# A change to a kernel

A Trainium2 kernel in Tile. Each change is traced through the code before it is run; then its result is given, and at the end why.

## The inputs

From the reference program:

~~~python
D_MODEL = 2048
BATCH = 1
SEQ = 512
DEPTH = 1
DEC_BATCH = 8
DEC_SEQ = 1
PAST_LEN = 4096
PAGE_SIZE = 128
D_A = D_MODEL // 2
HEAD = 64
H_A = D_A // HEAD
LORA_W = 64
LORA_A = 64
D_B = D_MODEL // 2
CONV_K = 31
PLE_DIM = 256
SHIFT_W = 3 * D_A + LORA_W + LORA_A
N_IN = SHIFT_W + D_A + 2 * D_B + D_B + 2 * D_MODEL
RMS_EPS = 1e-6
LN_EPS = 1e-5
GN_EPS = 64e-5
kernel_name = 'rwkv7_conformer_gated_hybrid_step'
_first_inputs = setup_inputs
_narrow_inputs = setup_inputs
~~~

The reference program's inputs, by name, type and shape:

~~~text
x_prompt: float32 [1, 512, 2048]
x_sample: float32 [8, 1, 2048]
state_shift: float32 [1, 8, 3200]
state_wkv: float32 [1, 8, 16, 64, 64]
state_conv: float32 [1, 8, 30, 1024]
p_prompt: float32 [1, 1, 512, 256]
p_sample: float32 [1, 8, 1, 256]
norm_g: float32 [1, 2048]
w_in: float32 [1, 2048, 11392]
shift_mu: float32 [1, 3200]
w0: float32 [1, 1024]
w_lora_b: float32 [1, 64, 1024]
a0: float32 [1, 1024]
a_lora_b: float32 [1, 64, 1024]
k_k: float32 [1, 1024]
k_a: float32 [1, 1024]
r_k: float32 [1, 16, 64]
lnx_g: float32 [1, 1024]
lnx_b: float32 [1, 1024]
w_proj_a: float32 [1, 1024, 2048]
conv_w: float32 [1, 31, 1024]
conv_b: float32 [1, 1024]
cln_g: float32 [1, 1024]
cln_b: float32 [1, 1024]
w_proj_b: float32 [1, 1024, 2048]
w_out: float32 [1, 2048, 2048]
w_ple: float32 [1, 256, 2048]
w_ple_gate: float32 [1, 2048, 2048]
final_g: float32 [2048]
~~~

## The kernel

This version passes the check below.

~~~python
import math
from contextlib import ExitStack
import numpy as np
import concourse.bass as bass
import concourse.tile as tile
from concourse import mybir
F32 = mybir.dt.float32
F32R = mybir.dt.float32r
AF = mybir.ActivationFunctionType
ALU = mybir.AluOpType
AX = mybir.AxisListType
PSUM = bass.MemoryType.PSUM
DRAM = bass.MemoryType.DRAM
P = 128
T = 520
NPR = 512
NS = 8
HF = T // 2
KD = 16
NCH = 8
CDEC = math.exp(-0.5)
RMS_EPS = 1e-6
LN_EPS = 1e-5
GN_EPS = 64e-5
O_MU, O_W0, O_A0, O_KK, O_KA, O_RK, O_LG, O_LB = 0, 25, 33, 41, 49, 57, 65, 73
O_CW, O_CB, O_CG, O_CBB, O_NG, O_FG, N_PRM = 81, 329, 337, 345, 353, 369, 385
C_ID, C_CEN, C_BD, C_ONE, C_GM, C_RM, C_TT, N_CST = 0, 128, 256, 384, 512, 640, 1152, 1408
M_R, M_K, M_V, M_L, M_GA, M_GLA, M_GLB, M_GB, M_SA, M_SB = 0, 8, 16, 24, 25, 33, 41, 49, 57, 73
TILES = [M_L]
for _p in range(8):
    TILES += [M_K + _p, M_R + _p, M_V + _p, M_GA + _p, M_GLB + _p, M_GLA + _p, M_GB + _p]
    TILES += [M_SA + 2 * _p + _i for _i in range(2)]
TILES += [M_SA + _i for _i in range(16, 32)]
def body(nc, tc, a):
    with ExitStack() as es:
        es.enter_context(tc.manual_schedule(engines={mybir.EngineType.PE}))
        pool = lambda name, **k: es.enter_context(tc.tile_pool(name=name, **k))
        cp = pool("cp", bufs=1)
        wp = pool("wp", bufs=3)
        xp = pool("xp", bufs=2 * KD)
        pm = pool("pm", bufs=2, space=PSUM)
        pa = pool("pa", bufs=4, space=PSUM)
        dr = pool("dr", bufs=1, space=DRAM)
        def dtile(name, shape):
            return dr.tile(shape, F32, name=name, tag=name)
        sga_d = dtile("sga_d", [KD, P, T])
        sgb_d = dtile("sgb_d", [KD, P, T])
        oa_d = dtile("oa_d", [8, P, T])
        c_d = dtile("c_d", [8, P, T])
        gb_d = dtile("gb_d", [8, P, T])
        sv_d = dtile("sv_d", [6, NS, 1024])
        os_d = dtile("os_d", [NS, 1024])
        dma = nc.sync.dma_start
        vec, act, gps = nc.vector, nc.scalar.activation, nc.gpsimd
        def tt(eng, out, x, y, op):
            eng.tensor_tensor(out, x, y, op=op)
        def split(x, hi, lo):
            act(hi, x, AF.Copy)
            tt(vec, lo, x, hi.bitcast(F32), ALU.subtract)
        seq = []
        for m in TILES:
            seq += [a["win"][m][:, 0:8], a["win"][m][:, 8:16]]
        for j in range(KD):
            seq += [a["wpa"][j], a["wpb"][j]]
        for j in range(KD):
            seq += [a["wout"][j][:, 0:8], a["wout"][j][:, 8:16]]
        for j in range(KD):
            seq += [a["wpg"][j][:, 0:8], a["wpg"][j][:, 8:16], a["wpl"][j]]
        loaded, ready = [], []
        def load():
            n = len(loaded)
            if n < len(seq):
                kc = seq[n].shape[1]
                w = wp.tile([P, 8, P], F32, name="w", bufs=2)
                dma(out=w[:, :kc], in_=seq[n])
                loaded.append(w[:, :kc])
        def prepare():
            n = len(ready)
            w = loaded[n]
            kc = w.shape[1]
            wh = wp.tile([P, 8, P], F32R, name="wh", bufs=3)
            wl = wp.tile([P, 8, P], F32R, name="wl", bufs=3)
            ready.append((wh, wl))
            for k in range(0, kc, 4):
                ks = slice(k, min(k + 4, kc))
                split(w[:, ks], wh[:, ks], wl[:, ks])
                yield 3
        used = [0]
        gens = []
        def start(g, first=False):
            gens.insert(0 if first else len(gens), [0, g])
        def tick():
            for e in list(gens):
                if e[0] > 0:
                    e[0] -= 1
                    continue
                try:
                    e[0] = (next(e[1]) or 1) - 1
                except StopIteration:
                    gens.remove(e)
        def gemm(nk, xs):
            o = pm.tile([P, 2, 512], F32, name="mm")
            for k in range(nk):
                if k % 8 == 0:
                    n = used[0]
                    used[0] += 1
                    while len(loaded) < min(n + 4, len(seq)):
                        load()
                    for _ in range(len(ready), min(n + 3, len(loaded))):
                        start(prepare(), True)
                    wh, wl = ready[n]
                xh, xl = xs[k]
                for i, (w, x) in enumerate(((wh, xh), (wh, xl), (wl, xh))):
                    for h in range(2):
                        nc.tensor.matmul(o[:, h, :HF], lhsT=w[:, k % 8, :], rhs=x[:, h * HF:(h + 1) * HF],
                                         start=(k == 0 and i == 0), stop=(k == nk - 1 and i == 2))
                tick()
            return o[:, :, :HF]
        def drain():
            while gens:
                tick()
        v2 = lambda ap: ap.rearrange("p (h t) -> p h t", h=2)
        prm = cp.tile([P, N_PRM], F32, name="prm")
        dma(out=prm, in_=a["prm"])
        col = lambda o, i: prm[:, o + i:o + i + 1]
        nsh = cp.tile([P, 25, 9], F32, name="nsh")
        bvs = cp.tile([P, 8, NS], F32, name="bvs")
        sls = cp.tile([P, 8, NS], F32, name="sls")
        twh = cp.tile([P, T], F32R, name="twh")
        twl = cp.tile([P, T], F32R, name="twl")
        rs = cp.tile([P, T], F32, name="rs")
        sxs = ExitStack()
        sx = sxs.enter_context(tc.tile_pool(name="sx", bufs=1))
        xn, xts = [], []
        for k in range(KD):
            x = sx.tile([P, T], F32, name="x", bufs=16)
            dma(out=x, in_=a["xT"][k])
            xh = xp.tile([P, T], F32R, name="xh", tag="x")
            xl = xp.tile([P, T], F32R, name="xl", tag="x")
            act(xh, x, AF.Copy, scale=col(O_NG, k))
            vec.scalar_tensor_tensor(xl, x, col(O_NG, k), xh.bitcast(F32), op0=ALU.mult, op1=ALU.subtract)
            xn.append((xh, xl))
            xts.append(x)
            if k in (1, 7):
                load()
                for _ in prepare():
                    pass
        cst = cp.tile([P, N_CST], F32, name="cst")
        dma(out=cst, in_=a["cst"])
        muss = cp.tile([P, 25, NS], F32, name="muss")
        dma(out=muss, in_=a["ssT"])
        ident = cst[:, C_ID:C_ID + P]
        cen = cst[:, C_CEN:C_CEN + P]
        bd = cst[:, C_BD:C_BD + P]
        ones = cst[:, C_ONE:C_ONE + P]
        gmask = cst[:, C_GM:C_GM + P]
        rmask = cst[:, C_RM:C_RM + NPR]
        ttinit = cst[:, C_TT:C_TT + 256]
        eps = cp.tile([P, 4], F32, name="eps")
        gps.memset(eps[:, 0:1], RMS_EPS)
        gps.memset(eps[:, 1:2], LN_EPS)
        gps.memset(eps[:, 2:3], GN_EPS)
        cr = cp.tile([P, 3, P], F32R, name="cr")
        bdr, cenr, oner = cr[:, 0, :], cr[:, 1, :], cr[:, 2, :]
        omu = cp.tile([P, 25], F32, name="omu")
        oka = cp.tile([P, 8], F32, name="oka")
        def aux(name="aux"):
            return pa.tile([P, 512], F32, name=name, tag="aux")
        def colsum(lhsT, hi, lo, n):
            out = []
            step = n if n <= 512 else HF
            for h in range(0, n, step):
                o = aux()
                nc.tensor.matmul(o[:, :step], lhsT=lhsT, rhs=hi[:, h:h + step], start=True, stop=False)
                nc.tensor.matmul(o[:, :step], lhsT=lhsT, rhs=lo[:, h:h + step], start=False, stop=True)
                out.append((h, step, o))
            return out
        def stats():
            acc = [None, None]
            for k in range(KD):
                j = int(k % 8 in (1, 4, 6))
                sq = sx.tile([P, T], F32, name=f"sq{j}", bufs=4 - j)
                if j:
                    tt(gps, sq, xts[k], xts[k], ALU.mult)
                else:
                    act(sq, xts[k], AF.Square)
                if acc[j] is None:
                    acc[j] = sq
                else:
                    tt(gps if j else vec, acc[j], acc[j], sq, ALU.add)
            gps.tensor_scalar(omu, prm[:, O_MU:O_MU + 25], -1.0, 1.0, op0=ALU.mult, op1=ALU.add)
            gps.tensor_scalar(oka, prm[:, O_KA:O_KA + 8], -1.0, 1.0, op0=ALU.mult, op1=ALU.add)
            tt(gps, muss, muss, prm[:, O_MU:O_MU + 25].unsqueeze(2).to_broadcast([P, 25, NS]), ALU.mult)
            for i, x in enumerate((bd, cen, ones)):
                act(cr[:, i, :], x, AF.Copy)
            yield 26
            for h in range(2):
                hs = slice(h * HF, (h + 1) * HF)
                o = aux()
                for j in range(2):
                    nc.tensor.matmul(o[:, :HF], lhsT=ones, rhs=acc[j][:, hs], start=(j == 0), stop=(j == 1))
                act(rs[:, hs], o[:, :HF], AF.Sqrt, scale=1.0 / 2048, bias=eps[:, 0:1])
                vec.reciprocal(rs[:, hs], rs[:, hs])
        start(stats())
        o_lora = gemm(16, xn)
        o_k0 = gemm(16, xn)
        sxs.close()
        kqs = ExitStack()
        kq = kqs.enter_context(tc.tile_pool(name="kq", bufs=1, side="right", reuse_waits="tile"))
        gs = ExitStack()
        gp = gs.enter_context(tc.tile_pool(name="gp", bufs=14, reuse_waits="tile"))
        kp = gs.enter_context(tc.tile_pool(name="kp", bufs=1, reuse_waits="tile"))
        def gt(name):
            return gp.tile([P, T], F32, name=name, tag="g")
        def parts(x, n=T):
            hi = gp.tile([P, T], F32R, name="hi", tag="g")[:, :n]
            lo = gp.tile([P, T], F32R, name="lo", tag="g")[:, :n]
            split(x, hi, lo)
            return hi, lo
        def et(name):
            return kp.tile([P, T], F32, name=name, tag="e", bufs=6)
        def scaled(o):
            p = et("p")
            tt(vec, v2(p), o, v2(rs), ALU.mult)
            return p
        def shifted(m, o, out):
            p = scaled(o)
            q = et("q")
            act(q[:, 1:T], p[:, 0:T - 1], AF.Copy, scale=col(O_MU, m))
            gps.tensor_copy(nsh[:, m, :], p[:, 511:520])
            gps.memset(q[:, 0:1], 0.0)
            gps.tensor_copy(q[:, NPR:T], muss[:, m, :])
            vec.scalar_tensor_tensor(out, p, omu[:, m:m + 1], q, op0=ALU.mult, op1=ALU.add)
        def silu(o, out):
            p = scaled(o)
            s = et("sg")
            act(s, p, AF.Sigmoid)
            tt(gps, out, p, s, ALU.mult)
        tw = et("tw")
        shifted(M_L, o_lora, tw)
        act(tw[0:64, :], tw[0:64, :], AF.Tanh)
        split(tw, twh, twl)
        def half(h):
            return slice(64 * h, 64 * h + 64)
        tts = kq.tile([P, NCH, 64], F32, name="tts")
        gps.memset(tts, 0.0)
        d11 = kq.tile([P, NCH, 32], F32, name="d11")
        gps.memset(d11, 0.0)
        flag = {"inv": False, "done": -1}
        def wkv(p, k, box):
            lor = kq.tile([P, P], F32, name="lor")
            dma(out=lor, in_=a["lora"][:, p * P:(p + 1) * P])
            kk = gt("kk")
            act(kk, k, AF.Copy, scale=col(O_KK, p))
            sq = gt("sq")
            act(sq, kk, AF.Square)
            sh, sl_ = parts(sq)
            yield 4
            lorh = kq.tile([P, P], F32R, name="lorh")
            lorl = kq.tile([P, P], F32R, name="lorl")
            split(lor, lorh, lorl)
            yield 2
            sg = gt("sig")
            av = gt("a")
            for j, (out, off) in enumerate(((sg, O_W0), (av, O_A0))):
                js = half(j)
                for h in range(2):
                    hs = slice(h * HF, (h + 1) * HF)
                    o = aux()
                    for i, (w, x) in enumerate(((lorh, twh), (lorh, twl), (lorl, twh))):
                        nc.tensor.matmul(o[:, :HF], lhsT=w[js, :], rhs=x[js, hs], start=(i == 0), stop=(i == 2))
                    act(out[:, hs], o[:, :HF], AF.Sigmoid, bias=col(off, p))
                yield 2
            cs = gt("cs")
            vec.tensor_tensor_scan(cs[:, :NPR], rmask, sg[:, :NPR], initial=0.0, op0=ALU.mult, op1=ALU.add)
            yield 2
            rn = sq
            for h, n, o in colsum(bdr, sh, sl_, T):
                vec.tensor_scalar(rn[:, h:h + n], o[:, :n], 1e-24, None, op0=ALU.max)
            act(rn, rn, AF.Sqrt)
            vec.reciprocal(rn, rn)
            vec.scalar_tensor_tensor(kk, kk, -1.0, rn, op0=ALU.mult, op1=ALU.mult)
            yield 4
            sp = kq.tile([P, 6, NS], F32, name="sp", bufs=2)
            ep = gt("ep").rearrange("p (c t) -> p c t", t=65)
            act(ep[:, :, 1:65], cs[:, :NPR].rearrange("p (c t) -> p c t", t=64), AF.Exp, scale=-CDEC)
            em = cs
            act(em[:, :NPR], cs[:, :NPR], AF.Exp, scale=CDEC)
            act(sp[:, 0, :], sg[:, NPR:], AF.Exp, scale=-CDEC)
            gps.memset(ep[:, :, 0:1], 1.0)
            b = gt("b")
            vec.scalar_tensor_tensor(b, kk, -1.0, av, op0=ALU.mult, op1=ALU.mult)
            kf = av
            gps.tensor_scalar(kf, av, col(O_KA, p), oka[:, p:p + 1], op0=ALU.mult, op1=ALU.add)
            tt(gps, kf, kf, k, ALU.mult)
            while "r" not in box:
                yield 1
            r = box["r"]
            yield 4
            rk = gt("rk")
            vec.scalar_tensor_tensor(rk, r, col(O_RK, p), kf, op0=ALU.mult, op1=ALU.mult)
            rh, rl = parts(rk)
            while "v" not in box or flag["done"] < p - 1:
                yield 1
            v = box["v"]
            bv = gt("bv")
            yield 3
            for h, n, o in colsum(bdr, rh, rl, T):
                tt(vec, bv[:, h:h + n], o[:, :n], v[:, h:h + n], ALU.mult)
            gps.tensor_copy(bvs[:, p, :], bv[:, NPR:])
            suv = kq.tile([P, 2, NCH, 2, 64], F32, name="suv")
            oe = aux().rearrange("p (w x) -> p w x", x=P)
            oo = aux().rearrange("p (w x) -> p w x", x=P)
            for w in range(4):
                nc.tensor.transpose(oe[:, w, :], v[:, w * P:(w + 1) * P], ident)
            for w in range(3):
                nc.tensor.transpose(oo[:, w, :], v[:, 64 + w * P:192 + w * P], ident)
            nc.tensor.transpose(oo[0:64, 3, :], v[:, 448:512], ident)
            nc.tensor.matmul(oo[64:128, 3, 0:64], lhsT=v[0:64, 0:64], rhs=ident[0:64, 0:64], start=True, stop=True)
            def put(out, x):
                n = x.shape[1]
                act(out, x.unsqueeze(2).to_broadcast([64, n, 2, 64]), AF.Copy)
            put(suv[64:128, 0, 1::2], oe[64:128, :, 0:64])
            put(suv[0:64, 1, 0::2], oe[0:64, :, 64:128])
            put(suv[64:128, 0, 2::2], oo[64:128, 0:3, 0:64])
            put(suv[64:128, 0, 0:1], oo[64:128, 3:4, 0:64])
            put(suv[0:64, 1, 1::2], oo[0:64, :, 64:128])
            gps.memset(suv[0:64, 0, 0, 0, :], 0.0)
            gps.memset(suv[64:128, 1, 0, 0, :], 0.0)
            ar = [kq.tile([P, NCH, 2, 64], F32, name=f"ar{h}") for h in range(2)]
            bk = kq.tile([P, NCH, 2, 64], F32, name="bk")
            ch = lambda x: x[:, :NPR].rearrange("p (c t) -> p c t", t=64)
            for h in range(2):
                s = half(h)
                tt(vec, ar[h][s, :, 0, :], ch(kk)[s], ep[s, :, 0:64], ALU.mult)
                tt(gps, ar[h][s, :, 1, :], ch(r)[s], ep[s, :, 1:65], ALU.mult)
                tt(vec, bk[s, :, h, :], ch(b)[s], ch(em)[s], ALU.mult)
                tt(gps, bk[s, :, 1 - h, :], ch(kf)[s], ch(em)[s], ALU.mult)
            for i, x in enumerate((kk, b, kf, r, v)):
                vec.tensor_copy(sp[:, 1 + i, :], x[:, NPR:])
            yield 9
            nb = kq.tile([P, NCH, 2, 64], F32, name="nb")
            f2 = lambda x: x.rearrange("p c a t -> p c (a t)")
            for h in range(2):
                s, u = half(h), half(1 - h)
                for c0 in (0, 4):
                    o = aux().rearrange("p (c x) -> p c x", x=P)
                    for c in range(4):
                        nc.tensor.matmul(o[:, c, :], lhsT=bk[s, c0 + c].rearrange("p a t -> p (a t)"),
                                         rhs=ar[h][s, c0 + c].rearrange("p a t -> p (a t)"), start=True, stop=True)
                    mk = lambda s: gmask[s].unsqueeze(1).to_broadcast([64, 4, P])
                    tt(vec, f2(nb[s, c0:c0 + 4]), o[s], mk(s), ALU.mult)
                    tt(vec, f2(ar[h][u, c0:c0 + 4]), o[u], mk(u), ALU.mult)
                    yield 2
            flag["inv"] = True
            nd = dr.tile([2, NCH, 2, 32, 32], F32, name="nd", tag="nd", bufs=2)
            td = dr.tile([2, NCH, 2, 32, 32], F32, name="td", tag="td", bufs=2)
            for h in range(2):
                for e in range(2):
                    dma(out=nd[h, :, e].rearrange("c s t -> s c t"),
                        in_=nb[h * 64 + e * 32:h * 64 + e * 32 + 32, :, 0, e * 32:e * 32 + 32])
            o = aux()
            nc.tensor.transpose(o[:48, :P], sp.rearrange("p a b -> p (a b)"), ident)
            st = kq.tile([48, P], F32, name="st")
            act(st, o[:48, :P], AF.Copy)
            dma(out=sv_d.rearrange("v b c -> (v b) c")[:, p * P:(p + 1) * P], in_=st)
            bh = bk.rearrange("p c a t -> p c (a t)")
            tt(gps, bh, bh, ep[:, :, 64:65].to_broadcast([P, NCH, P]), ALU.mult)
            ni = kq.tile([P, 32, 32], F32, name="ni")
            for g in range(4):
                dma(out=ni[g * 32:(g + 1) * 32], in_=nd.rearrange("h c e s t -> (h c e) s t"))
            yield 5
            gps.memset(ni.rearrange("p s t -> p (s t)")[:, 0::33], 1.0)
            ti = kq.tile([P, 8, 32], F32, name="ti")
            gps.tensor_scalar(ti.rearrange("p i t -> p (i t)"), ttinit, 1.0, 0.0, op0=ALU.mult, op1=ALU.add)
            yield 5
            bkt = kq.tile([P, NCH, P], F32, name="bkt")
            for c0 in (0, 4):
                o = aux().rearrange("p (c x) -> p c x", x=P)
                for c in range(4):
                    nc.tensor.transpose(o[:, c, :], bh[:, c0 + c, :], ident)
                act(bkt[:, c0:c0 + 4, :], o, AF.Copy)
            for t in range(1, 32):
                tm = kq.tile([P, 8, 32], F32, name="tm", bufs=2)
                tt(vec, tm[:, :, :t + 1], ti[:, :, :t + 1],
                   ni[:, 0:t + 1, t].unsqueeze(1).to_broadcast([P, 8, t + 1]), ALU.mult)
                vec.tensor_reduce(ti[:, :, t], tm[:, :, :t + 1], axis=AX.X, op=ALU.add)
                yield 1
            flag["inv"] = False
            for g in range(4):
                dma(out=td.rearrange("h c e i t -> (h c e) i t")[:, g * 8:(g + 1) * 8, :], in_=ti[g * 32:(g + 1) * 32])
            for h in range(2):
                gps.memset(tts[h * 64:h * 64 + 32, :, 32:64], 0.0)
                for e in range(2):
                    dma(out=tts[h * 64 + e * 32:h * 64 + e * 32 + 32, :, e * 32:e * 32 + 32],
                        in_=td[h, :, e].rearrange("c i t -> i c t"))
                vec.transpose(d11[h * 64:h * 64 + 32], tts[h * 64:h * 64 + 32, :, 0:32])
            yield 15
            o = aux().rearrange("p (c x) -> p c x", x=64)
            for c in range(NCH):
                for h in range(2):
                    s = half(h)
                    nc.tensor.matmul(o[s, c, 0:32], lhsT=nb[s, c, 0, :], rhs=d11[s, c, :], start=True, stop=True)
            yt = kq.tile([P, NCH, 32], F32, name="yt")
            act(yt, o[:, :, 0:32], AF.Copy)
            yield 3
            o = aux().rearrange("p (c x) -> p c x", x=64)
            for c in range(NCH):
                for h in range(2):
                    s = half(h)
                    nc.tensor.matmul(o[h * 64:h * 64 + 32, c, 0:32], lhsT=yt[s, c, :], rhs=tts[s, c, 32:64], start=True, stop=True)
            for h in range(2):
                vec.tensor_copy(tts[h * 64:h * 64 + 32, :, 32:64], o[h * 64:h * 64 + 32, :, 0:32])
            oc = aux("oc").rearrange("p (c x) -> p c x", x=64)
            sf = kq.tile([P, 64], F32, name="sf")
            for c in range(NCH):
                x = aux().rearrange("p (c x) -> p c x", x=64)
                for h in range(2):
                    nc.tensor.matmul(x[half(h), 0, :], lhsT=ar[h][:, c, 0, :], rhs=suv[:, h, c, 0, :], start=True, stop=True)
                for h in range(2):
                    nc.tensor.matmul(oc[half(h), c, :], lhsT=suv[:, h, c, 0, :], rhs=ar[h][:, c, 1, :], start=True, stop=False)
                xs = kq.tile([P, 64], F32, name="xs", bufs=2)
                vec.tensor_copy(xs, x[:, 0, :])
                yield 2
                for h in range(2):
                    s = half(h)
                    nc.tensor.matmul(x[s, 1, :], lhsT=tts[s, c, :], rhs=xs[s, :], start=True, stop=True)
                vec.tensor_copy(suv[0:64, 0, c, 1, :], x[0:64, 1, :])
                act(suv[64:128, 1, c, 1, :], x[64:128, 1, :], AF.Copy)
                yield 2
                for h in range(2):
                    nc.tensor.matmul(x[half(h), 2, :], lhsT=bkt[:, c, h * 64:h * 64 + 64], rhs=suv[:, h, c, 1, :], start=True, stop=True)
                for h in range(2):
                    s = half(h)
                    nc.tensor.matmul(oc[s, c, :], lhsT=suv[s, h, c, 1, :], rhs=nb[s, c, 1, :], start=False, stop=True)
                for h in range(2):
                    s = half(h)
                    out = suv[s, h, c + 1, 0, :] if c + 1 < NCH else sf[s]
                    vec.scalar_tensor_tensor(out, suv[s, h, c, 0, :], ep[s, c, 64:65], x[s, 2, :], op0=ALU.mult, op1=ALU.add)
                yield 2
            flag["done"] = p
            dma(out=a["wkv_p"][p], in_=sf)
            og = gt("og")[:, :NPR]
            yield from gnorm(oc.rearrange("p c x -> p (c x)"), og, NPR)
            sl = box["sl"]
            gps.tensor_copy(sls[:, p, :], sl[:, NPR:])
            act(og, og, AF.Identity, scale=col(O_LG, p), bias=col(O_LB, p))
            tt(gps, og, og, bv[:, :NPR], ALU.add)
            tt(gps, og, og, sl[:, :NPR], ALU.mult)
            dma(out=oa_d[p, :, 0:NPR], in_=og)
        def gnorm(o, og, n):
            oh, ol = parts(o, n)
            yield 3
            (_, _, oc), = colsum(cenr, oh, ol, n)
            sq = gt("sq")[:, :n]
            act(sq, oc[:, :n], AF.Square)
            sh, sl = parts(sq, n)
            yield 4
            (_, _, va), = colsum(bdr, sh, sl, n)
            act(sq, va[:, :n], AF.Sqrt, scale=1.0 / 64, bias=eps[:, 2:3])
            vec.reciprocal(sq, sq)
            tt(vec, og, oc[:, :n], sq, ALU.mult)
            yield 2
        csum = kp.tile([P, T], F32, name="csum")
        def conv(i, u):
            while flag["inv"]:
                yield 1
            sc = kp.tile([P, NS, 31], F32, name="sc")
            dma(out=sc[:, :, 0:30], in_=a["scT"][:, i])
            gps.tensor_copy(sc[:, :, 30], u[:, NPR:])
            dma(out=a["conv_s"][:, i], in_=sc[:, :, 1:31])
            dma(out=a["conv_p"][:, i], in_=u[:, NPR - 30:NPR])
            c = kp.tile([P, T], F32, name="c")
            cw = prm[:, O_CW + 31 * i:O_CW + 31 * i + 31]
            tm = kp.tile([P, NS, 31], F32, name="tm2")
            tt(gps, tm, sc, cw.unsqueeze(1).to_broadcast([P, NS, 31]), ALU.mult)
            yield 4
            vec.tensor_reduce(c[:, NPR:], tm, axis=AX.X, op=ALU.add)
            act(c[:, NPR:], c[:, NPR:], AF.Identity, bias=col(O_CB, i))
            act(c[:, :NPR], u[:, :NPR], AF.Identity, scale=cw[:, 30:31], bias=col(O_CB, i))
            for k in range(30):
                d = 30 - k
                while flag["inv"]:
                    yield 1
                vec.scalar_tensor_tensor(c[:, d:NPR], u[:, 0:NPR - d], cw[:, k:k + 1], c[:, d:NPR], op0=ALU.mult, op1=ALU.add)
                yield 1 + k % 2
            dma(out=c_d[i], in_=c)
            if i == 0:
                gps.tensor_scalar(csum, c, 1.0, 0.0, op0=ALU.mult, op1=ALU.add)
            else:
                tt(gps, csum, csum, c, ALU.add)
        def merge(j):
            p = scaled(gemm(16, xn))
            act(p, p, AF.Sigmoid)
            dma(out=(sga_d[j] if j < 16 else sgb_d[j - 16]), in_=p)
        def samples():
            sv = gp.tile([P, 6, 64], F32, name="sv", tag="g")
            dma(out=sv, in_=sv_d.rearrange("v b (h j) -> (b h) v j", j=64))
            oso = kp.tile([P, 64], F32, name="oso")
            bc8 = lambda i: sv[:, i, :].unsqueeze(1).to_broadcast([P, 8, 64])
            for i0 in range(0, 64, 8):
                s0 = gp.tile([P, 8, 64], F32, name="s0", tag="g")
                dma(out=s0, in_=a["swkv"][:, i0:i0 + 8, :])
                t1 = gp.tile([P, 8, 64], F32, name="t1", tag="g")
                sa = kp.tile([P, 8], F32, name="sa", bufs=2)
                tt(gps, t1, s0, bc8(1), ALU.mult)
                vec.tensor_reduce(sa, t1, axis=AX.X, op=ALU.add)
                tt(gps, s0, s0, bc8(0), ALU.mult)
                tt(vec, t1, sa.unsqueeze(2).to_broadcast([P, 8, 64]), bc8(2), ALU.mult)
                tt(vec, s0, s0, t1, ALU.add)
                tt(vec, t1, sv[:, 5, i0:i0 + 8].unsqueeze(2).to_broadcast([P, 8, 64]), bc8(3), ALU.mult)
                tt(gps, s0, s0, t1, ALU.add)
                dma(out=a["wkv_s"][:, i0:i0 + 8, :], in_=s0)
                tt(gps, t1, s0, bc8(4), ALU.mult)
                vec.tensor_reduce(oso[:, i0:i0 + 8], t1, axis=AX.X, op=ALU.add)
                yield 8
            dma(out=os_d.rearrange("b (h i) -> (b h) i", i=64), in_=oso)
            ost = [gp.tile([NS, 512], F32, name="ost", tag="g") for _ in range(2)]
            for h in range(2):
                dma(out=ost[h], in_=os_d[:, h * 512:(h + 1) * 512])
            yield 10
            o = aux()
            for p in range(8):
                nc.tensor.transpose(o[:, p * NS:(p + 1) * NS], ost[p // 4][:, p % 4 * P:(p % 4 + 1) * P], ident[:NS, :NS])
            og = gt("ogs")[:, :64]
            yield from gnorm(o[:, :64], og, 64)
            oa = og.rearrange("p (a b) -> p a b", b=NS)
            bc = lambda off: prm[:, off:off + 8].unsqueeze(2).to_broadcast([P, 8, NS])
            tt(vec, oa, oa, bc(O_LG), ALU.mult)
            tt(vec, oa, oa, bc(O_LB), ALU.add)
            tt(vec, oa, oa, bvs, ALU.add)
            tt(vec, oa, oa, sls, ALU.mult)
            dma(out=oa_d[:, :, NPR:].rearrange("a p b -> p a b"), in_=oa)
        cbs = []
        def lnorm():
            mean = gt("mean")
            for h, n, o in colsum(oner, *parts(csum), T):
                act(mean[:, h:h + n], o[:, :n], AF.Copy, scale=1.0 / 1024)
            yield 2
            vs = None
            for i in range(8):
                c = gt("c")
                dma(out=c, in_=c_d[i])
                tt(vec, c, c, mean, ALU.subtract)
                sq = et("sq")
                act(sq, c, AF.Square)
                if vs is None:
                    vs = sq
                else:
                    tt(vec, vs, vs, sq, ALU.add)
                cbs.append(c)
                yield 2
            yield 3
            rl = gt("rl")
            vh, vl = parts(vs)
            yield 2
            for h, n, o in colsum(oner, vh, vl, T):
                act(rl[:, h:h + n], o[:, :n], AF.Sqrt, scale=1.0 / 1024, bias=eps[:, 1:2])
            vec.reciprocal(rl, rl)
            yield 6
            for i in range(8):
                c = cbs[i]
                tt(vec, c, c, rl, ALU.mult)
                act(c, c, AF.Identity, scale=col(O_CG, i), bias=col(O_CBB, i))
                s = et("sg")
                act(s, c, AF.Sigmoid)
                tt(vec, c, c, s, ALU.mult)
                g = et("gb")
                dma(out=g, in_=gb_d[i])
                tt(gps, c, c, g, ALU.mult)
                yield 3
        mj = 0
        for p in range(8):
            box = {}
            k = gt("k")
            shifted(M_K + p, gemm(16, xn) if p else o_k0, k)
            start(wkv(p, k, box))
            for m0, nm in ((M_R, "r"), (M_V, "v")):
                o = gemm(16, xn)
                x = gt(nm)
                shifted(m0 + p, o, x)
                box[nm] = x
            o = gemm(16, xn)
            sl = gt("sl")
            silu(o, sl)
            box["sl"] = sl
            s = scaled(gemm(16, xn))
            act(s, s, AF.Sigmoid)
            tt(gps, s, s, rs, ALU.mult)
            o = gemm(16, xn)
            u = kp.tile([P, T], F32, name="u", bufs=2)
            tt(vec, v2(u), o, v2(s), ALU.mult)
            start(conv(p, u))
            o = gemm(16, xn)
            s = et("gb")
            silu(o, s)
            dma(out=gb_d[p], in_=s)
            for _ in range(2):
                merge(mj)
                mj += 1
        dma(out=a["shift"], in_=nsh)
        while gens:
            merge(mj)
            mj += 1
        print("merges left after wkv:", 32 - mj)
        kqs.close()
        start(samples())
        start(lnorm())
        yp = pool("yp", bufs=16, side="right", reuse_waits="tile")
        def reload(i, pl, tag):
            x = et("y")
            dma(out=x, in_=oa_d[i])
            return hl(pl, x, tag)
        def hl(pl, x, tag):
            hi = pl.tile([P, T], F32R, name="hi", tag=tag)
            lo = pl.tile([P, T], F32R, name="lo", tag=tag)
            split(x, hi, lo)
            return hi, lo
        while mj < 32:
            merge(mj)
            mj += 1
        print("left", len(gens))
        drain()
        ya = [reload(i, yp, "y") for i in range(8)]
        yb = [hl(xp, cbs[i], "x") for i in range(8)]
        gs.close()
        g2 = pool("g2", bufs=16, reuse_waits="tile")
        sp2 = pool("sp2", bufs=8, reuse_waits="tile")
        def st(name):
            return sp2.tile([P, T], F32, name=name, tag="s")
        ms = []
        for j in range(KD):
            s1, s2 = st("s1"), st("s2")
            dma(out=s1, in_=sga_d[j])
            dma(out=s2, in_=sgb_d[j])
            tt(vec, v2(s1), gemm(8, ya), v2(s1), ALU.mult)
            tt(vec, v2(s2), gemm(8, yb), v2(s2), ALU.mult)
            tt(gps, s1, s1, s2, ALU.add)
            ms.append(hl(xp, s1, "x") if j < 8 else hl(g2, s1, "m"))
        hs = []
        for j in range(KD):
            x = st("x")
            dma(out=x, in_=a["xT"][j])
            tt(vec, v2(x), gemm(16, ms), v2(x), ALU.add)
            hs.append(hl(xp, x, "x") if j < 8 else hl(yp, x, "y"))
        ps = []
        for k in range(2):
            x = st("p")
            dma(out=x, in_=a["pT"][k])
            ps.append(hl(xp, x, "x"))
        acc = st("acc")
        h2 = []
        for j in range(KD):
            o = gemm(16, hs)
            s = st("s")
            act(v2(s), o, AF.Sigmoid)
            tt(vec, v2(s), gemm(2, ps), v2(s), ALU.mult)
            h = g2.tile([P, T], F32, name="h2", tag="m")
            tt(gps, h, hs[j][0].bitcast(F32), hs[j][1].bitcast(F32), ALU.add)
            tt(vec, h, h, s, ALU.add)
            h2.append(h)
            if j == 0:
                act(acc, h, AF.Square)
            else:
                sq = st("sq")
                act(sq, h, AF.Square)
                tt(vec, acc, acc, sq, ALU.add)
        rf = st("rf")
        acch = hl(sp2, acc, "s")
        for h, n, o in colsum(oner, *acch, T):
            act(rf[:, h:h + n], o[:, :n], AF.Sqrt, scale=1.0 / 2048, bias=eps[:, 0:1])
            vec.reciprocal(rf[:, h:h + n], rf[:, h:h + n])
        for j in range(KD):
            y = h2[j]
            vec.scalar_tensor_tensor(y, y, col(O_FG, j), rf, op0=ALU.mult, op1=ALU.mult)
            dma(out=a["y"][j], in_=y)
def arrange(i):
    c = np.ascontiguousarray
    f = np.float32
    tiles = lambda w, n: c(np.asarray(w).reshape(n, P, -1, P).transpose(2, 1, 0, 3))
    ch = lambda v: np.asarray(v).reshape(-1, P).T
    g = {}
    g["win"] = tiles(i["w_in"][0], 16)
    g["wpa"] = tiles(i["w_proj_a"][0], 8)
    g["wpb"] = tiles(i["w_proj_b"][0], 8)
    g["wout"] = tiles(i["w_out"][0], 16)
    g["wpg"] = tiles(i["w_ple_gate"][0], 16)
    g["wpl"] = tiles(i["w_ple"][0], 2)
    x = np.concatenate([i["x_prompt"][0], i["x_sample"][:, 0]], 0)
    g["xT"] = c(x.T.reshape(KD, P, T))
    p = np.concatenate([i["p_prompt"][0, 0], i["p_sample"][0, :, 0]], 0)
    g["pT"] = c(p.T.reshape(2, P, T))
    cw = np.asarray(i["conv_w"])[0].T.reshape(8, P, 31).transpose(1, 0, 2).reshape(P, 248)
    g["prm"] = c(np.concatenate([ch(i["shift_mu"]), ch(i["w0"]), ch(i["a0"]), ch(i["k_k"]), ch(i["k_a"]), ch(i["r_k"]),
                                 ch(i["lnx_g"]), ch(i["lnx_b"]), cw, ch(i["conv_b"]), ch(i["cln_g"]), ch(i["cln_b"]),
                                 ch(i["norm_g"]), ch(i["final_g"])], 1))
    g["lora"] = c(np.concatenate([i["w_lora_b"][0], i["a_lora_b"][0]], 0))
    g["ssT"] = c(np.asarray(i["state_shift"])[0].reshape(NS, 25, P).transpose(2, 1, 0))
    g["scT"] = c(np.asarray(i["state_conv"])[0].reshape(NS, 30, 8, P).transpose(3, 2, 0, 1))
    g["swkv"] = c(np.asarray(i["state_wkv"])[0].reshape(P, 64, 64))
    r = np.arange(P)
    e = np.eye(P, dtype=f)
    bd = (r[:, None] // 64 == r[None, :] // 64).astype(f)
    t = np.arange(64)
    gm = np.concatenate([(r[:, None] % 64 < t), (r[:, None] % 64 <= t)], 1).astype(f)
    rm = np.broadcast_to((np.arange(NPR) % 64 != 0).astype(f), (P, NPR))
    ti = ((r[:, None, None] // 32 * 8 + np.arange(8)[None, :, None]) == np.arange(32)[None, None, :]).astype(f).reshape(P, 256)
    g["cst"] = c(np.concatenate([e, e - bd / f(64), bd, np.ones((P, P), f), gm, rm, ti], 1))
    return g
SHAPES = {"y": (KD, P, T), "shift": (P, 25, 9), "wkv_p": (8, P, 64), "conv_p": (P, 8, 30),
          "wkv_s": (P, 64, 64), "conv_s": (P, 8, NS, 30)}
def gather(r):
    c = np.ascontiguousarray
    y = np.asarray(r["y"]).reshape(2048, T).T
    sh = np.asarray(r["shift"]).transpose(2, 1, 0).reshape(9, 3200)
    return (c(y[:NPR])[None], c(y[NPR:])[:, None],
            c(sh[0:1])[None],
            c(np.asarray(r["wkv_p"]).reshape(16, 64, 64).transpose(0, 2, 1))[None, None],
            c(np.asarray(r["conv_p"]).transpose(2, 1, 0).reshape(30, 1024))[None, None],
            c(sh[1:9])[None],
            np.asarray(r["wkv_s"]).reshape(1, NS, 16, 64, 64),
            c(np.asarray(r["conv_s"]).transpose(2, 3, 1, 0).reshape(NS, 30, 1024))[None])
def kernel(**inputs):
    import concourse.bacc as bacc
    from concourse.bass_utils import run_bass_kernel_spmd
    arrays = arrange({k: np.asarray(v) for k, v in inputs.items()})
    nc = bacc.Bacc("TRN2", target_bir_lowering=False, num_devices=1)
    a = {k: nc.dram_tensor("in_" + k, v.shape, F32, kind="ExternalInput").ap() for k, v in arrays.items()}
    for k, s in SHAPES.items():
        a[k] = nc.dram_tensor("out_" + k, s, F32, kind="ExternalOutput").ap()
    with tile.TileContext(nc) as tc:
        body(nc, tc, a)
    r = run_bass_kernel_spmd(nc, [{"in_" + k: v for k, v in arrays.items()}], core_ids=[0])
    return gather({k: r.results[0]["out_" + k] for k in SHAPES})
~~~

## The check

Each version is built for the chip and then run in the instruction-level simulator with its race detector on. The run must end, and the outputs must be finite and agree with the reference within bounds. A version can fail by a data race, a semaphore race, a deadlock, NaN or inf, wrong values, a read of memory that it has not written, or a refusal by the build. The simulator fills memory that was never written with NaN and refuses most reads of bytes that still belong to an earlier tile. Tile gives a tile its slot at its first write; tiles of one tag take their slots in the order in which the code first writes them, while other ready work may be reordered; a deadlock over slots is found when the kernel is built.

## Change 1, to the kernel above

~~~diff
--- before.py
+++ after.py
@@ -72,7 +72,9 @@
             if n < len(seq):
                 kc = seq[n].shape[1]
                 w = wp.tile([P, 8, P], F32, name="w", bufs=2)
-                dma(out=w[:, :kc], in_=seq[n])
+                for k in range(0, kc, 4 if n == 0 else 8):
+                    ks = slice(k, min(k + (4 if n == 0 else 8), kc))
+                    dma(out=w[:, ks], in_=seq[n][:, ks])
                 loaded.append(w[:, :kc])
         def prepare():
             n = len(ready)
@@ -120,8 +122,12 @@
             while gens:
                 tick()
         v2 = lambda ap: ap.rearrange("p (h t) -> p h t", h=2)
+        eps = cp.tile([P, 4], F32, name="eps")
+        for i, v in enumerate((RMS_EPS, LN_EPS, GN_EPS, 0.0)):
+            vec.memset(eps[:, i:i + 1], v)
+        act(eps[:, 3:4], eps[:, 0:1], AF.Copy)
         prm = cp.tile([P, N_PRM], F32, name="prm")
-        dma(out=prm, in_=a["prm"])
+        dma(out=prm[:, O_NG:], in_=a["prm"][:, O_NG:])
         col = lambda o, i: prm[:, o + i:o + i + 1]
         nsh = cp.tile([P, 25, 9], F32, name="nsh")
         bvs = cp.tile([P, 8, NS], F32, name="bvs")
@@ -141,7 +147,7 @@
             vec.scalar_tensor_tensor(xl, x, col(O_NG, k), xh.bitcast(F32), op0=ALU.mult, op1=ALU.subtract)
             xn.append((xh, xl))
             xts.append(x)
-            if k in (1, 7):
+            if k in (0, 6):
                 load()
                 for _ in prepare():
                     pass
@@ -156,10 +162,7 @@
         gmask = cst[:, C_GM:C_GM + P]
         rmask = cst[:, C_RM:C_RM + NPR]
         ttinit = cst[:, C_TT:C_TT + 256]
-        eps = cp.tile([P, 4], F32, name="eps")
-        gps.memset(eps[:, 0:1], RMS_EPS)
-        gps.memset(eps[:, 1:2], LN_EPS)
-        gps.memset(eps[:, 2:3], GN_EPS)
+        dma(out=prm[:, :O_NG], in_=a["prm"][:, :O_NG])
         cr = cp.tile([P, 3, P], F32R, name="cr")
         bdr, cenr, oner = cr[:, 0, :], cr[:, 1, :], cr[:, 2, :]
         omu = cp.tile([P, 25], F32, name="omu")
@@ -246,7 +249,7 @@
         gps.memset(tts, 0.0)
         d11 = kq.tile([P, NCH, 32], F32, name="d11")
         gps.memset(d11, 0.0)
-        flag = {"inv": False, "done": -1}
+        flag = {"inv": None, "done": -1, "conv": 0, "cb": False}
         def wkv(p, k, box):
             lor = kq.tile([P, P], F32, name="lor")
             dma(out=lor, in_=a["lora"][:, p * P:(p + 1) * P])
@@ -255,11 +258,11 @@
             sq = gt("sq")
             act(sq, kk, AF.Square)
             sh, sl_ = parts(sq)
-            yield 4
+            yield 5
             lorh = kq.tile([P, P], F32R, name="lorh")
             lorl = kq.tile([P, P], F32R, name="lorl")
             split(lor, lorh, lorl)
-            yield 2
+            yield 3
             sg = gt("sig")
             av = gt("a")
             for j, (out, off) in enumerate(((sg, O_W0), (av, O_A0))):
@@ -273,7 +276,7 @@
                 yield 2
             cs = gt("cs")
             vec.tensor_tensor_scan(cs[:, :NPR], rmask, sg[:, :NPR], initial=0.0, op0=ALU.mult, op1=ALU.add)
-            yield 2
+            yield 4
             rn = sq
             for h, n, o in colsum(bdr, sh, sl_, T):
                 vec.tensor_scalar(rn[:, h:h + n], o[:, :n], 1e-24, None, op0=ALU.max)
@@ -304,7 +307,7 @@
                 yield 1
             v = box["v"]
             bv = gt("bv")
-            yield 3
+            yield 8
             for h, n, o in colsum(bdr, rh, rl, T):
                 tt(vec, bv[:, h:h + n], o[:, :n], v[:, h:h + n], ALU.mult)
             gps.tensor_copy(bvs[:, p, :], bv[:, NPR:])
@@ -352,7 +355,6 @@
                     tt(vec, f2(nb[s, c0:c0 + 4]), o[s], mk(s), ALU.mult)
                     tt(vec, f2(ar[h][u, c0:c0 + 4]), o[u], mk(u), ALU.mult)
                     yield 2
-            flag["inv"] = True
             nd = dr.tile([2, NCH, 2, 32, 32], F32, name="nd", tag="nd", bufs=2)
             td = dr.tile([2, NCH, 2, 32, 32], F32, name="td", tag="td", bufs=2)
             for h in range(2):
@@ -364,13 +366,15 @@
             st = kq.tile([48, P], F32, name="st")
             act(st, o[:48, :P], AF.Copy)
             dma(out=sv_d.rearrange("v b c -> (v b) c")[:, p * P:(p + 1) * P], in_=st)
+            if p == 7:
+                start(rest())
             bh = bk.rearrange("p c a t -> p c (a t)")
             tt(gps, bh, bh, ep[:, :, 64:65].to_broadcast([P, NCH, P]), ALU.mult)
             ni = kq.tile([P, 32, 32], F32, name="ni")
             for g in range(4):
                 dma(out=ni[g * 32:(g + 1) * 32], in_=nd.rearrange("h c e s t -> (h c e) s t"))
             yield 5
-            gps.memset(ni.rearrange("p s t -> p (s t)")[:, 0::33], 1.0)
+            vec.memset(ni.rearrange("p s t -> p (s t)")[:, 0::33], 1.0)
             ti = kq.tile([P, 8, 32], F32, name="ti")
             gps.tensor_scalar(ti.rearrange("p i t -> p (i t)"), ttinit, 1.0, 0.0, op0=ALU.mult, op1=ALU.add)
             yield 5
@@ -384,9 +388,9 @@
                 tm = kq.tile([P, 8, 32], F32, name="tm", bufs=2)
                 tt(vec, tm[:, :, :t + 1], ti[:, :, :t + 1],
                    ni[:, 0:t + 1, t].unsqueeze(1).to_broadcast([P, 8, t + 1]), ALU.mult)
-                vec.tensor_reduce(ti[:, :, t], tm[:, :, :t + 1], axis=AX.X, op=ALU.add)
+                last = vec.tensor_reduce(ti[:, :, t], tm[:, :, :t + 1], axis=AX.X, op=ALU.add)
                 yield 1
-            flag["inv"] = False
+            flag["inv"] = last.ins
             for g in range(4):
                 dma(out=td.rearrange("h c e i t -> (h c e) i t")[:, g * 8:(g + 1) * 8, :], in_=ti[g * 32:(g + 1) * 32])
             for h in range(2):
@@ -395,7 +399,7 @@
                     dma(out=tts[h * 64 + e * 32:h * 64 + e * 32 + 32, :, e * 32:e * 32 + 32],
                         in_=td[h, :, e].rearrange("c i t -> i c t"))
                 vec.transpose(d11[h * 64:h * 64 + 32], tts[h * 64:h * 64 + 32, :, 0:32])
-            yield 15
+            yield 27
             o = aux().rearrange("p (c x) -> p c x", x=64)
             for c in range(NCH):
                 for h in range(2):
@@ -411,6 +415,7 @@
                     nc.tensor.matmul(o[h * 64:h * 64 + 32, c, 0:32], lhsT=yt[s, c, :], rhs=tts[s, c, 32:64], start=True, stop=True)
             for h in range(2):
                 vec.tensor_copy(tts[h * 64:h * 64 + 32, :, 32:64], o[h * 64:h * 64 + 32, :, 0:32])
+            yield 4
             oc = aux("oc").rearrange("p (c x) -> p c x", x=64)
             sf = kq.tile([P, 64], F32, name="sf")
             for c in range(NCH):
@@ -437,13 +442,12 @@
                     s = half(h)
                     out = suv[s, h, c + 1, 0, :] if c + 1 < NCH else sf[s]
                     vec.scalar_tensor_tensor(out, suv[s, h, c, 0, :], ep[s, c, 64:65], x[s, 2, :], op0=ALU.mult, op1=ALU.add)
-                yield 2
+                yield 3
             flag["done"] = p
             dma(out=a["wkv_p"][p], in_=sf)
             og = gt("og")[:, :NPR]
             yield from gnorm(oc.rearrange("p c x -> p (c x)"), og, NPR)
             sl = box["sl"]
-            gps.tensor_copy(sls[:, p, :], sl[:, NPR:])
             act(og, og, AF.Identity, scale=col(O_LG, p), bias=col(O_LB, p))
             tt(gps, og, og, bv[:, :NPR], ALU.add)
             tt(gps, og, og, sl[:, :NPR], ALU.mult)
@@ -463,8 +467,7 @@
             yield 2
         csum = kp.tile([P, T], F32, name="csum")
         def conv(i, u):
-            while flag["inv"]:
-                yield 1
+            yield 8
             sc = kp.tile([P, NS, 31], F32, name="sc")
             dma(out=sc[:, :, 0:30], in_=a["scT"][:, i])
             gps.tensor_copy(sc[:, :, 30], u[:, NPR:])
@@ -478,47 +481,63 @@
             vec.tensor_reduce(c[:, NPR:], tm, axis=AX.X, op=ALU.add)
             act(c[:, NPR:], c[:, NPR:], AF.Identity, bias=col(O_CB, i))
             act(c[:, :NPR], u[:, :NPR], AF.Identity, scale=cw[:, 30:31], bias=col(O_CB, i))
+            while flag["inv"] is None:
+                yield 1
+            behind, flag["inv"] = flag["inv"], None
             for k in range(30):
                 d = 30 - k
-                while flag["inv"]:
-                    yield 1
-                vec.scalar_tensor_tensor(c[:, d:NPR], u[:, 0:NPR - d], cw[:, k:k + 1], c[:, d:NPR], op0=ALU.mult, op1=ALU.add)
+                with tc.issue_after(behind) if k == 0 else ExitStack():
+                    vec.scalar_tensor_tensor(c[:, d:NPR], u[:, 0:NPR - d], cw[:, k:k + 1], c[:, d:NPR], op0=ALU.mult, op1=ALU.add)
                 yield 1 + k % 2
             dma(out=c_d[i], in_=c)
             if i == 0:
                 gps.tensor_scalar(csum, c, 1.0, 0.0, op0=ALU.mult, op1=ALU.add)
             else:
                 tt(gps, csum, csum, c, ALU.add)
+            flag["conv"] += 1
         def merge(j):
             p = scaled(gemm(16, xn))
             act(p, p, AF.Sigmoid)
             dma(out=(sga_d[j] if j < 16 else sgb_d[j - 16]), in_=p)
+        def sample(sv, bc8, oso, blocks, i0):
+            s0 = blocks[i0 // 8]
+            t1 = gp.tile([P, 8, 64], F32, name="t1", tag="g")
+            t2 = gp.tile([P, 8, 64], F32, name="t2", tag="g")
+            sa = kp.tile([P, 8], F32, name="sa", bufs=2)
+            tt(gps, t1, s0, bc8(1), ALU.mult)
+            tt(gps, s0, s0, bc8(0), ALU.mult)
+            tt(gps, t2, sv[:, 5, i0:i0 + 8].unsqueeze(2).to_broadcast([P, 8, 64]), bc8(3), ALU.mult)
+            yield 3
+            vec.tensor_reduce(sa, t1, axis=AX.X, op=ALU.add)
+            tt(vec, t1, sa.unsqueeze(2).to_broadcast([P, 8, 64]), bc8(2), ALU.mult)
+            tt(vec, t1, t1, t2, ALU.add)
+            tt(vec, s0, s0, t1, ALU.add)
+            dma(out=a["wkv_s"][:, i0:i0 + 8, :], in_=s0)
+            tt(gps, t2, s0, bc8(4), ALU.mult)
+            yield 3
+            vec.tensor_reduce(oso[:, i0:i0 + 8], t2, axis=AX.X, op=ALU.add)
+            yield 1
         def samples():
             sv = gp.tile([P, 6, 64], F32, name="sv", tag="g")
             dma(out=sv, in_=sv_d.rearrange("v b (h j) -> (b h) v j", j=64))
             oso = kp.tile([P, 64], F32, name="oso")
             bc8 = lambda i: sv[:, i, :].unsqueeze(1).to_broadcast([P, 8, 64])
+            blocks = []
             for i0 in range(0, 64, 8):
                 s0 = gp.tile([P, 8, 64], F32, name="s0", tag="g")
                 dma(out=s0, in_=a["swkv"][:, i0:i0 + 8, :])
-                t1 = gp.tile([P, 8, 64], F32, name="t1", tag="g")
-                sa = kp.tile([P, 8], F32, name="sa", bufs=2)
-                tt(gps, t1, s0, bc8(1), ALU.mult)
-                vec.tensor_reduce(sa, t1, axis=AX.X, op=ALU.add)
-                tt(gps, s0, s0, bc8(0), ALU.mult)
-                tt(vec, t1, sa.unsqueeze(2).to_broadcast([P, 8, 64]), bc8(2), ALU.mult)
-                tt(vec, s0, s0, t1, ALU.add)
-                tt(vec, t1, sv[:, 5, i0:i0 + 8].unsqueeze(2).to_broadcast([P, 8, 64]), bc8(3), ALU.mult)
-                tt(gps, s0, s0, t1, ALU.add)
-                dma(out=a["wkv_s"][:, i0:i0 + 8, :], in_=s0)
-                tt(gps, t1, s0, bc8(4), ALU.mult)
-                vec.tensor_reduce(oso[:, i0:i0 + 8], t1, axis=AX.X, op=ALU.add)
-                yield 8
+                blocks.append(s0)
+                if i0 < 16:
+                    continue
+                yield from sample(sv, bc8, oso, blocks, i0 - 16)
+            yield from sample(sv, bc8, oso, blocks, 48)
+            yield from sample(sv, bc8, oso, blocks, 56)
+            yield 4
             dma(out=os_d.rearrange("b (h i) -> (b h) i", i=64), in_=oso)
             ost = [gp.tile([NS, 512], F32, name="ost", tag="g") for _ in range(2)]
             for h in range(2):
                 dma(out=ost[h], in_=os_d[:, h * 512:(h + 1) * 512])
-            yield 10
+            yield 14
             o = aux()
             for p in range(8):
                 nc.tensor.transpose(o[:, p * NS:(p + 1) * NS], ost[p // 4][:, p % 4 * P:(p % 4 + 1) * P], ident[:NS, :NS])
@@ -533,42 +552,63 @@
             dma(out=oa_d[:, :, NPR:].rearrange("a p b -> p a b"), in_=oa)
         cbs = []
         def lnorm():
+            yield 6
+            ch, cl = parts(csum)
+            for i in range(4):
+                c = gt("c")
+                dma(out=c, in_=c_d[i])
+                cbs.append(c)
+            yield 5
             mean = gt("mean")
-            for h, n, o in colsum(oner, *parts(csum), T):
+            for h, n, o in colsum(oner, ch, cl, T):
                 act(mean[:, h:h + n], o[:, :n], AF.Copy, scale=1.0 / 1024)
-            yield 2
+            yield 3
             vs = None
             for i in range(8):
-                c = gt("c")
-                dma(out=c, in_=c_d[i])
+                c = cbs[i]
                 tt(vec, c, c, mean, ALU.subtract)
                 sq = et("sq")
                 act(sq, c, AF.Square)
+                if i < 4:
+                    x = gt("c")
+                    dma(out=x, in_=c_d[i + 4])
+                    cbs.append(x)
+                yield 2
                 if vs is None:
                     vs = sq
                 else:
                     tt(vec, vs, vs, sq, ALU.add)
-                cbs.append(c)
-                yield 2
-            yield 3
-            rl = gt("rl")
             vh, vl = parts(vs)
-            yield 2
+            yield 4
+            rl = mean
             for h, n, o in colsum(oner, vh, vl, T):
                 act(rl[:, h:h + n], o[:, :n], AF.Sqrt, scale=1.0 / 1024, bias=eps[:, 1:2])
             vec.reciprocal(rl, rl)
-            yield 6
-            for i in range(8):
-                c = cbs[i]
-                tt(vec, c, c, rl, ALU.mult)
-                act(c, c, AF.Identity, scale=col(O_CG, i), bias=col(O_CBB, i))
-                s = et("sg")
-                act(s, c, AF.Sigmoid)
-                tt(vec, c, c, s, ALU.mult)
-                g = et("gb")
-                dma(out=g, in_=gb_d[i])
-                tt(gps, c, c, g, ALU.mult)
-                yield 3
+            yield 7
+            prev = None
+            for i in range(9):
+                if i < 8:
+                    c = cbs[i]
+                    g = et("gb")
+                    dma(out=g, in_=gb_d[i])
+                    tt(vec, c, c, rl, ALU.mult)
+                    act(c, c, AF.Identity, scale=col(O_CG, i), bias=col(O_CBB, i))
+                    s = et("sg")
+                    act(s, c, AF.Sigmoid)
+                    yield 2
+                if prev:
+                    c1, g1, s1 = prev
+                    tt(vec, c1, c1, s1, ALU.mult)
+                    tt(gps, c1, c1, g1, ALU.mult)
+                prev = (c, g, s)
+                yield 1
+        def rest():
+            yield 12
+            yield from samples()
+            while flag["conv"] < 8:
+                yield 1
+            yield from lnorm()
+            flag["cb"] = True
         mj = 0
         for p in range(8):
             box = {}
@@ -584,6 +624,7 @@
             sl = gt("sl")
             silu(o, sl)
             box["sl"] = sl
+            gps.tensor_copy(sls[:, p, :], sl[:, NPR:])
             s = scaled(gemm(16, xn))
             act(s, s, AF.Sigmoid)
             tt(gps, s, s, rs, ALU.mult)
@@ -599,13 +640,11 @@
                 merge(mj)
                 mj += 1
         dma(out=a["shift"], in_=nsh)
-        while gens:
+        while flag["done"] < 7:
             merge(mj)
             mj += 1
         print("merges left after wkv:", 32 - mj)
         kqs.close()
-        start(samples())
-        start(lnorm())
         yp = pool("yp", bufs=16, side="right", reuse_waits="tile")
         def reload(i, pl, tag):
             x = et("y")
~~~

### Trace

1. The hunks in order.
- `load()`: the weight DMA becomes two pieces for n == 0 and one piece otherwise; tag `w`.
- `eps` moves up, is filled by `vec.memset`, and gains an `act` Copy into column 3. `prm` loads from `O_NG` on first.
- Early weight loads move to k = 0 and 6. The rest of `prm` loads after `cst`.
- `flag` is redefined; wkv yields change (5, 3, 4, 8, 27, a new 4, 3); `flag["inv"]` becomes an instruction handle; `rest()` starts inside wkv 7; one memset goes from gps to vec; the `sls` copy moves to the main loop.
- `conv` waits once for a handle and uses `tc.issue_after`. `sample`/`samples` prefetch `s0` blocks (tag `g`, 14 slots). `lnorm` is pipelined (tags `g` and `e`, 14 and 6 slots). `rest` chains the two. The final merge loop stops at `flag["done"]`.

2. Loads. For n = 0, kc = 8 gives slices 0:4 and 4:8; otherwise `range(0, kc, 8)` gives one slice, 0:2 for `wpl`. All bytes that `prepare` reads are written. Loads at k = 0 and 6 still number two, which matches `bufs=2` for `w` and three for `wh`/`wl`. Closed.

3. `prm`. Before the second DMA only `col(O_NG, k)` is read, and columns 353:385 come from the first DMA. `omu`, `oka` and `muss` read `O_MU` and `O_KA` inside `stats`, which starts after `dma(out=prm[:, :O_NG]...)`. The two ranges meet at `O_NG`, so no column is left unwritten. `eps` columns 0..3 are all set before the Copy reads column 0. Closed.

4. Python ticks, with tick 0 as the first tick after wkv 0 starts. One p costs 9 gemms of 16, so 144 ticks. wkv 0: 5+3+2+2+4+4 = 20 (r is present since 16), +4 = 24, v at 32, +8 = 40, +9 = 49, +8 = 57, +5+5 = 67, +31 = 98 (handle set), +27+3+4 = 132, +8·7 = 188 (`done` = 0), and gnorm ends at 197. wkv p+1 passes its v wait when `done` rises, so each wkv adds 156: handle p at 98+156p, done p at 188+156p, done 7 at 1280.

5. Can a handle be overwritten or missed, leaving a conv spinning in `drain()`? conv p starts at 80+144p and reaches its wait at 92+144p. That is never later than 98+156p (p = 0: 92 against 98; p = 3: 524 against 566; p = 7: 1100 against 1190). conv p therefore takes handle p and resets it to None. It runs 45 ticks and ends at 143+156p. Eight handles meet eight convs, and `flag["conv"]` reaches 8 at 1235. No endless loop.

6. conv buffers. `c` has one slot: conv 6 ends at 1079 and conv 7 first writes `c` at 1100. `u` has two: u7 is written at 1088, and conv 5 ends at 923. The NoSync edge points from the first tap to an earlier traced VectorE instruction, so it cannot close a cycle by itself. That instruction is on the same engine as the tap; data dependencies stay with Tile.

7. Merge count. The p loop ends at 1136 with mj = 16. Tick 1280 falls in the tenth extra merge, so mj = 26 and the index stays below 32. `kqs.close()` follows tick 1295. wkv 7 finished at 1289, and its `sf` DMA was issued at 1280, so nothing touches `kq` later. The last six merges run to 1392.

8. `rest`. It is started at 1149 and reaches `samples` at 1162. `sv_d` is complete, since the `st` DMA of p = 7 precedes `start(rest())`. `sls[:, 7]` is written in the main loop at about 1056 and `bvs[:, 7]` at 1132, both before use near 1245. `rest` is defined before the p loop runs. Samples take 8·7 = 56 ticks, then 4, 14 and gnorm's 9: end at 1245. Convs are already 8.

9. Sample arithmetic. `t1` = s0·kk is traced before `s0` is scaled by w. `t2` = v·kf. Then s0 = s0·w + sa·b + t2, and the output uses `bc8(4)` = r. Blocks 0..40 run in the loop, then 48 and 56. Same value as before. `t2` is overwritten only after its last add. Closed.

10. Tag `g` near the wkv handover. At A (done of p−1), wkv 7 holds kk, av, cs, ep, b, rh, rl, r, v and sl = 10; wkv 6 holds bv and sl. At A+3 gnorm adds sq, hi and lo: 15 against 14 slots. PE order is manual: the `va` matmul is at A+7, and step B's colsum is now at A+8, where it used to be at A+3. Is this a deadlock? It needs every slot held by PE work behind `va`. kk, b, cs, av and r have their last reads in B on VectorE and GpSimd only (`ar`, `bk`, `sp` writes). Their inputs are ready, and `ar`/`bk`, last used by wkv 6 before A, are free. rh, rl and v need later PE work, and so do `ep` and `sl`. Those elementwise ops may run ahead of the blocked `lo`, so slots appear. It closes, on the scheduler's freedom to reorder ready work.

11. Tag `g` in the tail. At 1275 `vh` and `vl` join 8 c, mean, ep, bv and sl: exactly 14. The colsum at 1279 frees two before gnorm's oh and ol at 1280 (at most 14 with ep). At 1283 it is 9 + bv, sl, sq, sh, sl = 14. `rl = mean` takes no further slot; its last use as mean is the i = 7 subtract. Samples peak at sv, three s0, t1, t2 and 3 more = 9.

12. Tag `e`. The pipelined loop holds g and s of two steps = 4, plus one merge tile: 5 of 6. At i = 8 `prev` carries block 7, so every c is finished. Then `drain()` and the reads of `cbs` follow.

13. PSUM `aux`, 4 banks. At 1256: wkv 7's oc and x plus two colsum halves = 4; at 1279, after the last access to x, it is no more than that. Samples' gnorm: oc, x, its own oc and va = 4, and va's readers are traced with it. `pm` takes the other four banks. The skill's PSUM page gives eight banks. Closed.

14. Operands. `vec.memset` on strided SBUF fp32 and on `eps` is ordinary; the `sls` copy is SBUF to SBUF on GpSimd. DRAM reads of `c_d[i]` and `gb_d[i]` follow their writes in trace order.

15. Weighing. No certain fault was found. The riskiest place is step 10, the fifteenth `g` tile with B moved behind `va`; it is closed by the `tt(vec, ar[h][s, :, 0, :], ch(kk)[s], ...)` group, which frees slots without PE. Next is the exact 14 of step 11. The forecast is a pass, with a build-time deadlock over slots as the residual risk.

Verdict before the run: it passes the check (chance of passing: 76 in 100).

### Result

The version passed the check.

## Why change 1 passed

A near version read memory that it had not written, or went out of bounds:

~~~text
RuntimeError: Attempt to read data for sbuf tensor sls_91 (id: 10) accessed memory that's partially uninitialized
~~~

From that version to this one:

~~~diff
--- before.py
+++ after.py
@@ -449,5 +449,4 @@
             yield from gnorm(oc.rearrange("p c x -> p (c x)"), og, NPR)
             sl = box["sl"]
-            gps.tensor_copy(sls[:, p, :], sl[:, NPR:])
             act(og, og, AF.Identity, scale=col(O_LG, p), bias=col(O_LB, p))
             tt(gps, og, og, bv[:, :NPR], ALU.add)
@@ -626,4 +625,5 @@
             silu(o, sl)
             box["sl"] = sl
+            gps.tensor_copy(sls[:, p, :], sl[:, NPR:])
             s = scaled(gemm(16, xn))
             act(s, s, AF.Sigmoid)
~~~

The easiest place to break is the read of `sls` in `samples()`, `tt(vec, oa, oa, sls, ALU.mult)`, which takes all eight blocks. The change starts `rest()` inside wkv 7, at tick 1149, so that read is traced at tick 1245. wkv 7 itself ends only at 1289. The version holds because `gps.tensor_copy(sls[:, p, :], sl[:, NPR:])` now stands in the main loop directly after `box["sl"] = sl`, which puts the copy for p = 7 at about tick 1056.

The near version kept the copy after `yield from gnorm(...)` in `wkv`. There block 6 is copied at 1133, but block 7 is copied only at 1289, 44 ticks after the read. Blocks 0 to 6 were written and block 7 was not, which fits "sls_91 ... partially uninitialized". The message names the tensor, not the block; block 7 is the likely one, by count.

The deciding rule is how Tile orders accesses: it derives dependencies from accesses in traced order, so a write traced after the read cannot feed it. In the starting kernel `samples()` was started only after `while gens:` had emptied every wkv, which protected the late copy.

On a chip. No chip run of this version is shown, and a pass in the simulator leaves that open.

The trace in hindsight. The forecast was right. Step 8 decided it: it places the write of `sls[:, 7]` at about 1056 and the use near 1245, and the recount gives the same ticks. It did not say that the old position, at 1289, would have been too late, although step 7 gives 1289 as wkv 7's end. Step 10 rested on a guess about the scheduler, that ready elementwise work passes a blocked tile write; the pass settles that no slot deadlock arises for tag `g`, and that the exact fourteen of step 11 fits. Which order the scheduler chose is not shown.

To carry over. When a generator that consumes a shared tile is started before its producers have ended, count for the last producer whether each write, such as the p = 7 block of `sls`, is traced before the consumer's read.
